# Two-layer transformer stack with attention mixers and mixture-of-experts feed-forward layers

A Trainium2 kernel in Tile, and a series of changes to it. Each change is traced through the code, then its result is given.

`mixer1` and `mixer2` compute the token mixing of two layers over 256 tokens held as two 128-row halves `t`, and each hands an `MoE` object to `run`, which gathers tokens with one-hot matmuls, applies the experts pair by pair and scatters the results back. The matmul operand of `gather` is split into a rounded part `xhi` and a remainder `xlo`, and both are multiplied by `G` into one PSUM group. Most large SBUF tiles come from 24 tags: `slot` pops an index from the queue `empty`, and `free` appends it again. PSUM tiles share one tag with eight buffers. Semaphores and slot releases follow from the tile accesses in code order; most weights arrive by DMA through `chunk`.

## The inputs

The reference program's inputs, by name, type and shape:

~~~text
x: float32 [1, 256, 1024]
positions: int32 [1, 256]
meta_tokens: float32 [16, 1024]
pre_mix_norm: float32 [1, 1024]
w_in: float32 [1, 1024, 1952]
q_norm: float32 [1, 256]
w_uq: float32 [1, 256, 768]
kv_norm: float32 [1, 128]
w_ukv: float32 [1, 128, 1024]
conv_w: float32 [1, 3, 512]
attn_out_norm: float32 [1, 512]
conv_out_norm: float32 [1, 512]
w_out: float32 [1, 1024, 1024]
post_mix_norm: float32 [1, 1024]
pre_ffn_norm: float32 [1, 1024]
w_group_router: float32 [1, 1024, 4]
b_group_router: float32 [1, 4]
w_expert_router: float32 [1, 1024, 32]
b_expert_router: float32 [1, 32]
w_gate: float32 [1, 32, 1024, 256]
w_up: float32 [1, 32, 1024, 256]
w_down: float32 [1, 32, 256, 1024]
w_sh_gate: float32 [1, 1024, 256]
w_sh_up: float32 [1, 1024, 256]
w_sh_down: float32 [1, 256, 1024]
post_ffn_norm: float32 [1, 1024]
attn_norm_g_2: float32 [1, 1024]
w_in_2: float32 [1, 1024, 3072]
da_lambda_q1_2: float32 [1, 64]
da_lambda_k1_2: float32 [1, 64]
da_lambda_q2_2: float32 [1, 64]
da_lambda_k2_2: float32 [1, 64]
da_subln_g_2: float32 [1, 128]
w_out_2: float32 [1, 1024, 1024]
ffn_norm_g_2: float32 [1, 1024]
router_group_w_2: float32 [1, 1024, 4]
router_group_b_2: float32 [1, 4]
router_expert_w_2: float32 [1, 1024, 32]
router_expert_b_2: float32 [1, 32]
expert_w_gate_2: float32 [1, 32, 1024, 512]
expert_w_up_2: float32 [1, 32, 1024, 512]
expert_w_down_2: float32 [1, 32, 512, 1024]
final_norm_g_2: float32 [1024]
~~~

## The kernel

This version passes the check below. Parts that the changes do not touch are left out, as marked.

~~~python
import collections
import math
from contextlib import ExitStack
import numpy as np
import concourse.bass as bass
import concourse.tile as tile
from concourse import mybir
from concourse._compat import with_exitstack
F32 = mybir.dt.float32
F32R = mybir.dt.float32r
BF = mybir.dt.bfloat16
I32 = mybir.dt.int32
U32 = mybir.dt.uint32
AF = mybir.ActivationFunctionType
OP = mybir.AluOpType
AX = mybir.AxisListType
PSUM = bass.MemoryType.PSUM
D = 1024
T = 256
NM = 16
TA = T + NM
EPS = 1e-6
NEG = -1e30
NSLOT = 24
CH = 2048
ZA = 416
C = 64
def _consts():
    p = np.arange(128)
    c = {}
    c["ident"] = np.eye(128)
    c["iota"] = np.broadcast_to(np.arange(256), (128, 256))
    c["pslot"] = p[:, None] + 128.0 * np.arange(16)[None, :]
    c["goff"] = np.broadcast_to(256.0 * np.arange(8), (128, 8))
    c["eoff"] = np.broadcast_to(float(C) * np.arange(32), (128, 32))
    c["gid"] = np.broadcast_to(np.arange(32) // 8, (128, 32))
    c["before"] = (p[:, None] < p[None, :]).astype(float)
    tri = np.where(p[None, :] <= p[:, None], 0.0, NEG)
    c["mask"] = np.concatenate([np.zeros((128, 144)), tri], 1)
    c["freq"] = np.broadcast_to(
        (np.float32(1.0) / np.power(np.float32(10000.0), np.arange(0, 32, 2, dtype=np.float32) / np.float32(32))),
        (128, 16))
    c["mpos"] = (p - 16.0)[:, None]
    dist = np.abs(p[:, None] - p[None, :]).astype(float)
    dist = np.where(p[None, :] // 64 <= p[:, None] // 64, dist, 1e32)
    c["dist"] = np.concatenate([128.0 + p[:, None] - p[None, :], dist], 1)
    c["heads"] = (p[:, None] // 16 == np.arange(512)[None, :] // 64).astype(float)
    rel = np.arange(256)[None, :] - p[:, None]
    for h in range(4):
        g = math.log1p(-2.0 ** (-5.0 - h))
        c[f"dec{h}"] = np.where(rel >= 0, np.exp(g * np.maximum(rel, 0)), 0.0)
    return {k: np.ascontiguousarray(v, np.float32) for k, v in c.items()}
CONST_GROUPS = [["ident", "iota", "pslot", "goff", "eoff", "gid"], ["mask", "freq", "mpos", "before"],
                ["dist", "dec0", "dec1", "dec2", "dec3"], ["heads"]]
SMALL = [("qn", 2), ("kvn", 1), ("aon", 4), ("con", 4), ("cw", 12), ("pmn", 8), ("sub", 1),
         ("gn1", 8), ("an2", 8), ("gn2", 8), ("br1", 40), ("br2", 40)]
def _offsets(items):
    off, r = 0, {}
    for n, w in items:
        r[n] = (off, w)
        off += w
    return r, off
def layout(i):
# ... lines 64 to 77 left out
    o["wukv"] = ukv
    o["wo"] = kt(g("w_out")).reshape(128, 4, CH).transpose(1, 0, 2)
    o["sgu"] = np.concatenate([kt(g("w_sh_gate")), kt(g("w_sh_up"))], 2).reshape(128, 2, CH).transpose(1, 0, 2)
    o["sd"] = kt(g("w_sh_down")).reshape(128, 2048)
    def experts(wg, wu, wd, fw):
        kc = CH // (4 * fw)
        gu = np.concatenate([wg, wu], 2)
        gu = gu.reshape(16, 2, 8 // kc, kc, 128, 2 * fw).transpose(0, 2, 4, 3, 1, 5).reshape(16, 8 // kc, 128, CH)
        dn = wd.reshape(16, 2, fw // 256, 2, 128, 2, 512).transpose(0, 5, 2, 4, 3, 1, 6)
        return gu, dn.reshape(16, fw // 128, 128, CH)
    o["gu1"], o["dn1"] = experts(g("w_gate"), g("w_up"), g("w_down"), 256)
    o["gu2"], o["dn2"] = experts(g("expert_w_gate_2"), g("expert_w_up_2"), g("expert_w_down_2"), 512)
    w = kt(g("w_in_2"))
    nat = lambda a: w[:, :, a:a + 512].reshape(128, 2, CH).transpose(1, 0, 2)
    tr = lambda a: w[:, :, a:a + 512].reshape(128, 8, 2, 2, 128).transpose(2, 0, 3, 1, 4).reshape(2, 128, CH)
    o["wi2"] = np.stack([nat(2560), tr(0), tr(512), nat(1024), tr(1536), nat(2048)])
    o["wo2"] = kt(g("w_out_2")).reshape(128, 4, CH).transpose(1, 0, 2)
    o["wr"] = np.stack([np.concatenate([kt(g(a)), np.zeros((128, 8, 4), np.float32), kt(g(b))], 2).reshape(128, 320)
                        for a, b in (("w_group_router", "w_expert_router"),
                                     ("router_group_w_2", "router_expert_w_2"))])
    o["rows"] = np.stack([g("post_mix_norm"), g("post_ffn_norm"), f["final_norm_g_2"]])
    col = lambda v, n: v.reshape(n, 128).T
    row = lambda v: np.broadcast_to(v.reshape(1, -1), (128, v.size))
    pad = np.full((128, 4), NEG, np.float32)
    sm = {
        "qn": col(g("q_norm"), 2), "kvn": col(g("kv_norm"), 1), "aon": col(g("attn_out_norm"), 4),
        "con": col(g("conv_out_norm"), 4), "cw": g("conv_w").reshape(3, 4, 128).transpose(2, 1, 0).reshape(128, 12),
        "pmn": col(g("pre_mix_norm"), 8), "sub": col(g("da_subln_g_2"), 1),
        "gn1": col(g("pre_ffn_norm"), 8), "an2": col(g("attn_norm_g_2"), 8), "gn2": col(g("ffn_norm_g_2"), 8),
        "br1": np.concatenate([row(g("b_group_router")), pad, row(g("b_expert_router"))], 1),
        "br2": np.concatenate([row(g("router_group_b_2")), pad, row(g("router_expert_b_2"))], 1),
    }
    o["lam"] = np.concatenate([row(g(f"da_lambda_{n}_2")) for n in ("q1", "k1", "q2", "k2")], 1)
    o["small"] = np.concatenate([sm[n] for n, _ in SMALL], 1)
    cs = _consts()
    for n, grp in enumerate(CONST_GROUPS):
        o[f"c{n}"] = np.concatenate([cs[k] for k in grp], 1)
    return {k: np.ascontiguousarray(v) for k, v in o.items()}
class Builder:
    def __init__(self, ctx, tc, a, out):
        self.ctx, self.tc, self.nc, self.a, self.out = ctx, tc, tc.nc, a, out
        self.P = ctx.enter_context(tc.tile_pool(name="keep", bufs=1))
        self.S = ctx.enter_context(tc.tile_pool(name="slots", bufs=1))
        self.empty = collections.deque(range(NSLOT))
        self.held = {}
        self.ready = collections.deque()
        self.T = ctx.enter_context(tc.tile_pool(name="temps", bufs=2))
        self.ps = ctx.enter_context(tc.tile_pool(name="banks", bufs=8, space=PSUM))
        cs = {k: v.shape[1] for k, v in _consts().items()}
        self.coff = [_offsets([(k, cs[k]) for k in grp]) for grp in CONST_GROUPS]
        self.soff, self.sn = _offsets(SMALL)
    def slot(self, shape, name, dt=F32):
        i = self.empty.popleft()
        t = self.S.tile(shape, dt, name=name, tag=f"s{i}")
        self.held[id(t)] = (i, t)
        return t
    def free(self, *tiles):
        for t in tiles:
            self.empty.append(self.held.pop(id(t))[0])
    def bank(self):
        return self.ps.tile([128, 512], F32, name="bank")
    def tmp(self, shape, name, dt=F32, bufs=1):
        return self.T.tile(shape, dt, name=name, bufs=bufs)
    def ahead(self, *aps):
        self.ready.extend([self.load(ap) for ap in aps])
    def chunk(self, ap):
        return self.ready.popleft() if self.ready else self.load(ap)
    def load(self, ap):
        t = self.slot([128, CH], "chunk")
        n = ap.shape[-1]
        self.nc.sync.dma_start(t[:, :n], ap)
        return t
    def const(self, t, n, eng):
        offs, w = self.coff[n]
        eng.dma_start(t[:, :w], self.a[f"c{n}"])
        return {k: t[:, o:o + w] for k, (o, w) in offs.items()}
    def rows(self, first, n):
        t = self.slot([128, n, D], "rows")
        r = self.a["rows"]
        self.nc.sync.dma_start(t, bass.AP(tensor=r.tensor, offset=r.offset + first * D, ap=[[0, 128], [D, n], [1, D]]))
        return t
    def rsqrt(self, v, n):
        r = self.tmp([128, 8], "rs", bufs=4)[:, :n]
        self.nc.gpsimd.tensor_tensor(r, v, self.mhalf[:, :n], op=OP.pow)
        return r
    def rms(self, ss, n, width):
        v = self.tmp([128, 8], "ms", bufs=3)
        self.nc.vector.tensor_scalar(v[:, :n], ss, 1.0 / width, EPS, op0=OP.mult, op1=OP.add)
        return self.rsqrt(v[:, :n], n)
    def sumsq(self, eng, out, x, j):
        if eng == "act":
            self.nc.scalar.activation(j, x, AF.Square, accum_out=out)
        else:
            self.nc.vector.scalar_tensor_tensor(j, x, 1.0, x, op0=OP.mult, op1=OP.mult, accum_out=out)
    def evac(self, n, out, in_, scale=None):
        if n % 2:
            if scale is None:
                self.nc.vector.tensor_copy(out, in_)
            else:
                self.nc.vector.tensor_scalar(out, in_, scale, None, op0=OP.mult)
        else:
            self.nc.scalar.activation(out, in_, AF.Copy, scale=1.0 if scale is None else scale)
    def setup(self):
        nc, P, a = self.nc, self.P, self.a
        self.h = P.tile([128, 2, D], F32, name="h")
# ... lines 183 to 186 left out
        self.k = self.const(P.tile([128, self.coff[0][1]], F32, name="const0"), 0, nc.scalar)
        self.small = P.tile([128, self.sn], F32, name="small")
        nc.scalar.dma_start(self.small, a["small"])
        self.pos = P.tile([128, 2], I32, name="pos")
        nc.scalar.dma_start(self.pos, a["pos"])
        self.s = {k: self.small[:, o:o + w] for k, (o, w) in self.soff.items()}
        self.bef = P.tile([128, 128], BF, name="bef")
        self.onesb = P.tile([128, 128], BF, name="onesb")
        self.ones = P.tile([128, 2], F32, name="ones")
        self.ehalf = P.tile([128, 32], BF, name="ehalf")
        self.GS = P.tile([128, 1024], F32R, name="GS")
        self.mhalf = P.tile([128, 8], F32, name="mhalf")
        nc.gpsimd.memset(self.mhalf, -0.5)
    def late_setup(self, before):
        nc = self.nc
        nc.gpsimd.tensor_copy(self.bef, before)
        nc.gpsimd.tensor_scalar(self.ehalf, self.k["eoff"], 1.0 / 128, None, op0=OP.mult)
        nc.gpsimd.memset(self.onesb, 1.0)
        nc.gpsimd.memset(self.ones, 1.0)
    def squares(self, ss, x, t, junk, halves=(0, 1)):
        for e in halves:
            sl = slice(e * 512, e * 512 + 512)
            self.sumsq("act", ss[:, t, e:e + 1], x[:, t, sl], junk[:, sl])
    def root(self, r, ss, t):
        V = self.nc.vector
        V.tensor_scalar(ss[:, t, 2:3], ss[:, t, 0:1], 1.0 / D, EPS, op0=OP.mult, op1=OP.add)
        V.scalar_tensor_tensor(ss[:, t, 3:4], ss[:, t, 1:2], 1.0 / D, ss[:, t, 2:3], op0=OP.mult, op1=OP.add)
        self.nc.gpsimd.tensor_tensor(r[:, t:t + 1], ss[:, t, 3:4], self.mhalf[:, 0:1], op=OP.pow)
    def norms(self):
        return self.tmp([128, 2, 4], "nss", bufs=3), self.tmp([128, 2], "nr", bufs=3)
    def spread(self, p, r, n=128):
        self.nc.tensor.transpose(p, r.to_broadcast([n, 128]), self.k["ident"][:n, :n])
    def mixer1(self):
        nc, a, s = self.nc, self.a, self.s
        V, A, PE = nc.vector, nc.scalar, nc.tensor
# ... lines 222 to 225 left out
        def sub(shape):
            n = int(np.prod(shape[1:]))
            v = gen[:shape[0], off[0]:off[0] + n]
            off[0] += n
            if len(shape) == 2:
                return v
            names = "abcd"[:len(shape) - 1]
            return v.rearrange(f"p ({' '.join(names)}) -> p {' '.join(names)}",
                               **{c: d for c, d in zip(names[1:], shape[2:])})
# ... lines 235 to 318 left out
        def rope(dst, src, cosb, sinb, n):
            u = ru[:, :32 * n].rearrange("p (a b c) -> p a b c", b=2, c=16)
            v = rv[:, :32 * n].rearrange("p (a b c) -> p a b c", b=2, c=16)
            V.tensor_tensor(u, src, cosb, op=OP.mult)
            V.tensor_tensor(v, src, sinb, op=OP.mult)
            V.tensor_tensor(dst[:, :, 0], u[:, :, 0], v[:, :, 1], op=OP.subtract)
            V.tensor_tensor(dst[:, :, 1], u[:, :, 1], v[:, :, 0], op=OP.add)
# ... lines 326 to 329 left out
        def conv(i, done):
            for j in range(2):
                ck = self.chunk(a["wc"][2 * i + j])
                w = ck.rearrange("p (m k c) -> p m k c", m=2, k=8)
                for m in range(2):
                    p = bank()
                    for k in range(8):
                        PE.matmul(p[:, :258], w[:, m, k], x_(k, NM - 2, TA), start=k == 0, stop=k == 7)
                    done(2 * j + m, p[:, :258])
                self.free(ck)
# ... lines 340 to 412 left out
        P = lambda t, j: P0[:, j] if t == 0 else P1[j // 4][:, j % 4]
# ... lines 414 to 455 left out
        def feat_tot(sq):
            V.tensor_reduce(tot, sq.rearrange("p k t -> p t k"), axis=AX.X, op=OP.add)
# ... lines 458 to 469 left out
        def w_out(t, c, cks):
            pc = [bank(), bank()]
            for e in range(2):
                for k in range(4):
                    PE.matmul(pc[e], mT[:, 4 * c + k, t * 128:t * 128 + 128],
                              cks[k // 2][:, (k % 2) * D + e * 512:(k % 2) * D + e * 512 + 512],
                              start=k == 0, stop=k == 3)
                if c == 0 and t == 0 and e == 0:
                    ra.append(feat_rstd())
            return pc
        pT = self.slot([128, 2, 8, 128], "pT")
        sqa = self.slot([128, 4, T], "sqa")
        def turn_p(t):
            for e in range(2):
                hs = range(4 * e, 4 * e + 4)
                for kb in range(t + 1):
                    p = bank()
                    for j in hs:
                        PE.transpose(p[:, (j % 4) * 128:(j % 4) * 128 + 128],
                                     P(t, j)[:, NM + kb * 128:NM + kb * 128 + 128], id_)
                    self.evac(kb, pT[:, kb, 4 * e:4 * e + 4], p.rearrange("p (a b) -> p a b", b=128))
                src = P0[:, 4 * e:4 * e + 4, 0:NM] if t == 0 else P1[e][:, :, 0:NM]
                A.activation(pm[t][0][:, 64 * e:64 * e + 64].rearrange("p (h m) -> p h m", m=NM), src, AF.Copy)
            p = bank()
            PE.transpose(p[:, 0:128], pm[t][0], id_)
            self.evac(1, pm[t][1], p[:, 0:128])
        def attend(t):
            po = bank()
            for i in range(4):
                PE.matmul(po[:, i * 128:i * 128 + 128], vm[:, i * 128:i * 128 + 128], pm[t][1], start=True, stop=False)
                for e in range(2):
                    j = 2 * i + e
                    o = po[e * 64:e * 64 + 64, i * 128:i * 128 + 128]
                    for kb in range(t + 1):
                        PE.matmul(o, v[:, kb, j * 64:j * 64 + 64], pT[:, kb, j], start=False, stop=kb == t)
            pv = po.rearrange("p (m q) -> p m q", q=128)
            V.tensor_tensor(mT[:, 0:4, t * 128:t * 128 + 128], pv, s["aon"][:, :, None].to_broadcast([128, 4, 128]),
                            op=OP.mult)
            A.activation(sqa[:, :, t * 128:t * 128 + 128], pv, AF.Square)
        feat_tot(u[:, :, 0:T])
        turn_p(0)
        rc = feat_rstd(rx[:, 0:2])
        self.free(u)
        woc = [self.chunk(a["wo"][j]) for j in (2, 3)]
        def conv_out(t):
            for e, p in enumerate(w_out(t, 1, woc)):
                A.activation(mix[:, t, e * 512:e * 512 + 512], p, AF.Copy, scale=rc[:, t:t + 1])
        conv_out(0)
        attend(0)
        turn_p(1)
        self.free(P0, *P1)
        conv_out(1)
        self.free(*woc)
        attend(1)
        feat_tot(sqa)
        self.free(pT, v, cT)
        g1 = self.rows(0, 1)
        woa = [self.chunk(a["wo"][j]) for j in (0, 1)]
        pa = [w_out(t, 0, woa) for t in range(2)]
        self.free(*woa, gen, mT)
        moe = MoE(self, 1)
        ss, r = self.norms()
        def mixed(t):
            for e in range(2):
                me = mix[:, t, e * 512:e * 512 + 512]
                V.scalar_tensor_tensor(me, pa[t][e], ra[0][:, t:t + 1], me, op0=OP.mult, op1=OP.add)
            self.squares(ss, mix, t, moe.xhi[:, t])
            self.root(r, ss, t)
            for e in range(2):
                sl = slice(e * 512, e * 512 + 512)
                V.tensor_tensor(mix[:, t, sl], mix[:, t, sl], g1[:, 0, sl], op=OP.mult)
            for e in range(2):
                sl = slice(e * 512, e * 512 + 512)
                V.scalar_tensor_tensor(h[:, t, sl], mix[:, t, sl], r[:, t:t + 1], h[:, t, sl], op0=OP.mult, op1=OP.add)
        mixed(0)
        moe.turn(0)
        moe.squares(0)
        mixed(1)
        self.free(sqa, mix, g1)
        moe.root(0)
        moe.logits(0)
        moe.shared_in(0)
        moe.pick(0)
        moe.turn(1)
        moe.squares(1)
        moe.root(1)
        moe.logits(1)
        moe.place(0)
        moe.shared_in(1)
        self.free(moe.xT)
        moe.pick(1)
        moe.split(0)
        moe.shared_act(0)
        moe.split(1)
        moe.shared_act(1)
        moe.shared_out(0)
        moe.place(1)
        moe.rest(0)
        moe.rest(1)
        moe.shared_out(1)
        return moe
    def between(self, moe):
        ss, r = self.norms()
        made = {}
        def after(e):
            if e == 0:
                made["rows"], made["xs"], made["junk"] = self.rows(1, 1), self.slot([128, 2, D], "xs"), self.slot(
                    [128, 2, D], "junk")
            sl = slice(e * 512, e * 512 + 512)
            for t in range(2):
                self.squares(ss, moe.acc, t, made["junk"][:, t], (e,))
                self.nc.vector.tensor_tensor(made["xs"][:, t, sl], moe.acc[:, t, sl], made["rows"][:, 0, sl], op=OP.mult)
        self.link = moe.acc, made, ss, r
        return after
    def mixer2(self):
        nc, a, s = self.nc, self.a, self.s
        V, A, PE = nc.vector, nc.scalar, nc.tensor
        id_, h, bank = self.k["ident"], self.h, self.bank
        acc, made, ss, r = self.link
        rows, xs, junk = made["rows"], made["xs"], made["junk"]
        xT = self.slot([128, 8, T], "xT")
        ss2, r2 = self.norms()
        for t in range(2):
            self.root(r, ss, t)
        for t in range(2):
            for e in range(2):
                sl = slice(e * 512, e * 512 + 512)
                V.scalar_tensor_tensor(h[:, t, sl], xs[:, t, sl], r[:, t:t + 1], h[:, t, sl], op0=OP.mult, op1=OP.add)
                p = bank()
                for k in range(4):
                    PE.transpose(p[:, k * 128:k * 128 + 128], h[:, t, e * 512 + k * 128:e * 512 + k * 128 + 128], id_)
                for k in range(4):
                    A.activation(xT[:, 4 * e + k, t * 128:t * 128 + 128], p[:, k * 128:k * 128 + 128], AF.Copy,
                                 scale=s["an2"][:, 4 * e + k:4 * e + k + 1])
        for t in range(2):
            self.squares(ss2, h, t, junk[:, t])
            self.root(r2, ss2, t)
        self.free(acc, rows, xs, junk)
        misc = self.slot([128, 2048], "misc2")
        qz = self.slot([128, 4, 2, T], "qz")
        qrz = self.slot([128, 2, 2, T], "qrz")
        for z in (qz, qrz):
            nc.gpsimd.memset(z[64:128, :, 0], 0.0)
            nc.gpsimd.memset(z[0:64, :, 1], 0.0)
        lam = self.tmp([128, 8], "lam")
        lj = misc[:, 0:64]
# ... lines 616 to 623 left out
        def nat(i, out, f):
            p = [bank(), bank()]
            w = [self.chunk(a["wi2"][i, j]) for j in range(2)]
            for t in range(2):
                for k in range(8):
                    PE.matmul(p[t], xT[:, k, t * 128:t * 128 + 128], w[k // 4][:, k % 4 * 512:k % 4 * 512 + 512],
                              start=k == 0, stop=k == 7)
                A.activation(out[:, t], p[t], f, scale=r2[:, t:t + 1])
            self.free(*w)
        def tra(i, done):
            for j in range(2):
                ck = self.chunk(a["wi2"][i, j])
                w = ck.rearrange("p (m k c) -> p m k c", m=2, k=8)
                for m in range(2):
                    p = bank()
                    for k in range(8):
                        PE.matmul(p[:, :T], w[:, m, k], xT[:, k], start=k == 0, stop=k == 7)
                    done(2 * j + m, p[:, :T])
                self.free(ck)
# ... lines 643 to 651 left out
        def put_q(m, p):
            for e in range(2):
                hf = slice(64 * e, 64 * e + 64)
                V.scalar_tensor_tensor(qz[hf, m, e], p[hf], 0.125, rb[hf], op0=OP.mult, op1=OP.mult)
# ... lines 656 to 660 left out
        P = [self.slot([128, 4, 2, 128], "P0"), self.slot([128, 2, 2, 256], "P1"), self.slot([128, 2, 2, 256], "P1")]
# ... lines 662 to 690 left out
        def put_r(m, p):
            if m < 2:
                for e in range(2):
                    hf = slice(64 * e, 64 * e + 64)
                    V.tensor_tensor(qrz[hf, m, e], p[hf], rb[hf], op=OP.mult)
            else:
                V.scalar_tensor_tensor(krT[:, m - 2], p, 0.125, rb, op0=OP.mult, op1=OP.mult)
# ... lines 698 to 712 left out
        vr = self.slot([128, 2, 512], "vr")
        nat(5, vr, AF.Copy)
        self.free(xT)
        aT = [self.slot([128, 1, 4, 128], "aT0"), self.slot([128, 2, 4, 128], "aT1")]
        o = [self.slot([128, 2, 512], "o"), self.slot([128, 2, 512], "o")]
        mT = self.slot([128, 8, T], "mT")
        ssh = misc[:, 96:112].rearrange("p (c t j) -> p c t j", c=2, t=2)
        po = {}
        heads = lambda x: x.rearrange("p (j e) -> p j e", e=128)
        def normed(c, t):
            oc = o[c][:, t]
            A.activation(oc, po[c, t], AF.Square)
            V.tensor_reduce(ssh[:, c, t], heads(oc), axis=AX.X, op=OP.add)
            r = self.rms(ssh[:, c, t], 4, 128)
            V.tensor_tensor(heads(oc), heads(po[c, t]), r[:, :, None].to_broadcast([128, 4, 128]), op=OP.mult)
            if c:
                V.tensor_tensor(oc, oc, gs[:, t], op=OP.mult)
        def turned(c, t):
            p = bank()
            for j in range(4):
                PE.transpose(p[:, j * 128:j * 128 + 128], o[c][:, t, j * 128:j * 128 + 128], id_)
            A.activation(mT[:, 4 * c:4 * c + 4, t * 128:t * 128 + 128], p.rearrange("p (j q) -> p j q", q=128), AF.Copy,
                         scale=1.0 if c else lam[:, 5:6])
        for t in range(2):
            po[1, t] = bank()
            for j in range(4):
                sl = slice(j * 128, j * 128 + 128)
                PE.matmul(po[1, t][:, sl], s0[:, j, t * 128:t * 128 + 128], vr[:, 0, sl], start=True, stop=t == 0)
                if t:
                    PE.matmul(po[1, t][:, sl], s1[:, j], vr[:, 1, sl], start=False, stop=True)
            normed(1, t)
        for t in range(2):
            for kb in range(t + 1):
                p = bank()
                for j in range(4):
                    PE.transpose(p[:, j * 128:j * 128 + 128], pt(t, j)[:, 0, kb * 128:kb * 128 + 128], id_)
                A.activation(aT[t][:, kb], p.rearrange("p (j q) -> p j q", q=128), AF.Copy)
            po[0, t] = bank()
            for j in range(4):
                sl = slice(j * 128, j * 128 + 128)
                for kb in range(t + 1):
                    PE.matmul(po[0, t][:, sl], aT[t][:, kb, j], v[:, kb, sl], start=kb == 0, stop=kb == t)
            normed(0, t)
        self.free(*P, *aT, v, vr, s0, s1, gs, misc)
        moe = MoE(self, 2)
        wo = {c: [self.chunk(a["wo2"][2 * c + j]) for j in range(2)] for c in (1, 0)}
        pw = {}
        def w_out(t, c, halves=(0, 1)):
            for e in halves:
                if c == 1:
                    pw[t, e] = bank()
                for k in range(4):
                    PE.matmul(pw[t, e], mT[:, 4 * c + k, t * 128:t * 128 + 128],
                              wo[c][k // 2][:, (k % 2) * D + e * 512:(k % 2) * D + e * 512 + 512],
                              start=c == 1 and k == 0, stop=c == 0 and k == 3)
        def added(t, e):
            he = h[:, t, e * 512:e * 512 + 512]
            V.tensor_tensor(he, he, pw[t, e], op=OP.add)
            moe.squares(t, (e,))
        turned(1, 0)
        turned(1, 1)
        w_out(0, 1)
        turned(0, 0)
        w_out(0, 0)
        turned(0, 1)
        self.free(*o)
        added(0, 0)
        added(0, 1)
        w_out(1, 1)
        moe.turn(0)
        moe.root(0)
        w_out(1, 0, (0,))
        moe.logits(0)
        w_out(1, 0, (1,))
        self.free(*wo[1], *wo[0], mT)
        moe.split(0)
        moe.pick(0)
        added(1, 0)
        added(1, 1)
        moe.turn(1)
        moe.root(1)
        moe.place(0)
        moe.rest(0)
        moe.logits(1)
        moe.split(1)
        moe.pick(1)
        moe.place(1)
        moe.rest(1)
        self.free(moe.xT)
        return moe
    def ending(self):
        ss, r = self.norms()
        made = {}
        def after(e):
            if e == 0:
                made["rows"], made["out"] = self.rows(2, 1), self.slot([128, 2, D], "out")
            for t in range(2):
                self.squares(ss, self.h, t, made["out"][:, t], (e,))
        self.link = made, ss, r
        return after
    def final(self):
        nc, V = self.nc, self.nc.vector
        h = self.h
        made, ss, r = self.link
        grow, o = made["rows"][:, 0], made["out"]
        for t in range(2):
            self.root(r, ss, t)
        for t in range(2):
            for e in range(2):
                sl = slice(e * 512, e * 512 + 512)
                V.scalar_tensor_tensor(o[:, t, sl], h[:, t, sl], r[:, t:t + 1], grow[:, sl], op0=OP.mult, op1=OP.mult)
                (nc.sync, nc.scalar)[e].dma_start(self.out[t * 128:t * 128 + 128, sl], o[:, t, sl])
class MoE:
    def __init__(self, b, n):
        self.b, self.n = b, n
        self.FW = 256 if n == 1 else 512
        self.FC = self.FW // 128
        self.xhi = b.slot([128, 2, D], "xhi", F32R)
        self.xlo = b.slot([128, 2, D], "xlo", F32R)
        self.xT = b.slot([128, 8, T], "xT")
        misc = b.slot([128, 2048], "misc")
        self.misc = misc
        self.Rc, self.Wc, self.E = (misc[:, i * 512:i * 512 + 512] for i in range(3))
        self.off = 1536
        self.hids = b.slot([128, 4, 512], "hids")
        self.acc = b.slot([128, 2, D], "acc") if n == 1 else b.h
        self.wr = self.Wc[:, 0:320].rearrange("p (k c) -> p k c", c=40)
        b.nc.sync.dma_start(self.Wc[:, 0:320], b.a["wr"][n - 1])
        self.pl = b.bank()
        self.pr = b.bank()
        self.ss, self.r = b.norms()
        self.lg = self.part(2, 40)
        self.mk = self.part(32)
        self.el = self.part(32)
        self.M = self.part(2, 2, 32)
        self.ov = self.part(32)
        self.rank = self.part(2, 32)
        self.g8 = self.part(2, 8)
        self.top = self.part(2, 8)
        self.gi = self.part(8).bitcast(U32)
        self.idx = self.part(2, 8).bitcast(U32)
        self.Mb = self.part(2, 16).bitcast(BF)
        self.slot = self.part(2, 2)
        self.sgs = self.part(8, 2, 2)
        self.G = b.GS[:, 0:512].rearrange("p (t s) -> p t s", t=2)
        self.pg = {}
    def part(self, *shape):
        n = int(np.prod(shape))
        v = self.misc[:, self.off:self.off + n]
        self.off += n
        if len(shape) == 1:
            return v
        names = "abc"[:len(shape)]
        return v.rearrange(f"p ({' '.join(names)}) -> p {' '.join(names)}", **dict(zip(names[1:], shape[1:])))
    def squares(self, t, halves=(0, 1)):
        self.b.squares(self.ss, self.b.h, t, self.xhi[:, t], halves)
    def root(self, t):
        self.b.root(self.r, self.ss, t)
    def turn(self, t, halves=(0, 1)):
        b = self.b
        g = b.s[f"gn{self.n}"]
        for j in halves:
            p = b.bank()
            for k in range(4):
                b.nc.tensor.transpose(p[:, k * 128:k * 128 + 128],
                                      b.h[:, t, (4 * j + k) * 128:(4 * j + k) * 128 + 128], b.k["ident"])
            b.nc.vector.tensor_tensor(self.xT[:, 4 * j:4 * j + 4, t * 128:t * 128 + 128],
                                      p.rearrange("p (k t) -> p k t", t=128),
                                      g[:, 4 * j:4 * j + 4, None].to_broadcast([128, 4, 128]), op=OP.mult)
    def logits(self, t):
        b = self.b
        p = self.pl[:, t * 40:t * 40 + 40]
        for k in range(8):
            b.nc.tensor.matmul(p, self.xT[:, k, t * 128:t * 128 + 128], self.wr[:, k], start=k == 0, stop=k == 7)
        b.nc.vector.scalar_tensor_tensor(self.lg[:, t], p, self.r[:, t:t + 1], b.s[f"br{self.n}"],
                                         op0=OP.mult, op1=OP.add)
    def pick(self, t):
        b = self.b
        V, PE = b.nc.vector, b.nc.tensor
        lg, g8, gi, idx = self.lg[:, t], self.g8[:, t], self.gi, self.idx[:, t]
        V.max(g8, lg[:, 0:8])
        V.max_index(gi, g8, lg[:, 0:8])
        V.tensor_tensor(self.mk, b.k["gid"], gi[:, 0:1].to_broadcast([128, 32]), op=OP.not_equal)
        V.scalar_tensor_tensor(self.el, self.mk, NEG, lg[:, 8:40], op0=OP.mult, op1=OP.add)
        V.max(self.top[:, t], self.el)
        V.max_index(idx, self.top[:, t], self.el)
        V.tensor_tensor(self.M[:, t], b.k["iota"][:, None, 0:32].to_broadcast([128, 2, 32]),
                        idx[:, 0:2, None].to_broadcast([128, 2, 32]), op=OP.is_equal)
        V.tensor_tensor(self.Mb[:, t], self.M[:, t, 0], self.M[:, t, 1], op=OP.add)
        R = self.pr[:, t * 32:t * 32 + 32]
        PE.matmul(R, b.onesb, b.ehalf, start=True, stop=False)
        if t:
            PE.matmul(R, b.onesb, self.Mb[:, 0], start=False, stop=False)
        PE.matmul(R, b.bef, self.Mb[:, t], start=False, stop=True)
    def place(self, t):
        b = self.b
        V = b.nc.vector
        R = self.pr[:, t * 32:t * 32 + 32]
        V.scalar_tensor_tensor(self.ov, R, float(-C), b.k["eoff"], op0=OP.add, op1=OP.is_ge)
        V.scalar_tensor_tensor(self.ov, self.ov, 1e6, R, op0=OP.mult, op1=OP.add)
        for a in range(2):
            V.scalar_tensor_tensor(self.mk, self.M[:, t, a], 1.0, self.ov, op0=OP.mult, op1=OP.mult,
                                   accum_out=self.slot[:, t, a:a + 1])
        self.onehot(t, self.slot[:, t])
        V.tensor_tensor(self.rank[:, t], R, b.k["eoff"], op=OP.subtract)
    def onehot(self, t, s):
        V, io = self.b.nc.vector, self.b.k["iota"]
        E = self.E[:, t * 256:t * 256 + 256]
        V.tensor_scalar(E, io, s[:, 0:1], None, op0=OP.is_equal)
        V.scalar_tensor_tensor(self.G[:, t], io, s[:, 1:2], E, op0=OP.is_equal, op1=OP.add)
    def split(self, t):
        b = self.b
        for e in range(2):
            sl = slice(e * 512, e * 512 + 512)
            b.nc.scalar.activation(self.xhi[:, t, sl], b.h[:, t, sl], AF.Copy, scale=self.r[:, t:t + 1])
    def rest(self, t):
        b = self.b
        for e in range(2):
            sl = slice(e * 512, e * 512 + 512)
            b.nc.vector.scalar_tensor_tensor(self.xlo[:, t, sl], b.h[:, t, sl], self.r[:, t:t + 1],
                                             self.xhi[:, t, sl].bitcast(F32), op0=OP.mult, op1=OP.subtract)
    def shared_in(self, t):
        b = self.b
        if t == 0:
            self.sgu = [b.chunk(b.a["sgu"][j]) for j in range(2)]
        self.pg[t] = b.bank()
        for k in range(8):
            b.nc.tensor.matmul(self.pg[t], self.xT[:, k, t * 128:t * 128 + 128],
                               self.sgu[k // 4][:, (k % 4) * 512:(k % 4) * 512 + 512], start=k == 0, stop=k == 7)
        if t:
            b.free(*self.sgu)
    def shared_act(self, t):
        b = self.b
        hs, r = self.hids[:, t, 0:256], self.r[:, t:t + 1]
        b.nc.scalar.activation(hs, self.pg[t][:, 0:256], AF.Silu, scale=r)
        b.nc.vector.scalar_tensor_tensor(hs, self.pg[t][:, 256:512], r, hs, op0=OP.mult, op1=OP.mult)
    def shared_out(self, t):
        b = self.b
        hs, hT = self.hids[:, t, 0:256], self.hids[:, t, 256:512]
        if t == 0:
            self.sdn = b.chunk(b.a["sd"])
        p = b.bank()
        for f in range(2):
            b.nc.tensor.transpose(p[:, f * 128:f * 128 + 128], hs[:, f * 128:f * 128 + 128], b.k["ident"])
        b.nc.scalar.activation(hT, p[:, 0:256], AF.Copy)
        for e in range(2):
            p = b.bank()
            for f in range(2):
                b.nc.tensor.matmul(p, hT[:, f * 128:f * 128 + 128],
                                   self.sdn[:, f * D + e * 512:f * D + e * 512 + 512], start=f == 0, stop=f == 1)
            b.nc.scalar.activation(self.acc[:, t, e * 512:e * 512 + 512], p, AF.Copy)
        if t:
            b.free(self.sdn)
    def weights(self):
        b = self.b
        V, A, PE = b.nc.vector, b.nc.scalar, b.nc.tensor
        for t in range(2):
            PE.matmul(self.pr[:, 64:96], b.onesb, self.Mb[:, t], start=t == 0, stop=t == 1)
        V.tensor_tensor(self.sgs, self.slot[:, None].to_broadcast([128, 8, 2, 2]),
                        b.k["goff"][:, :, None, None].to_broadcast([128, 8, 2, 2]), op=OP.subtract)
        cnt = b.tmp([128, 1], "cnt")
        V.tensor_reduce(cnt, self.pr[:, 64:96], axis=AX.X, op=OP.max)
# ... lines 975 to 990 left out
    def run(self, after):
        b, n = self.b, self.n
        nc, tc, a = b.nc, b.tc, b.a
        V, A, PE = nc.vector, nc.scalar, nc.tensor
        id_, kc, bank, tmp = b.k["ident"], b.k, b.bank, b.tmp
        FW, FC = self.FW, self.FC
        gu_d, dn_d = a[f"gu{n}"], a[f"dn{n}"]
        kpc = CH // (4 * FW)
        xhi, xlo, hids, acc, G = self.xhi, self.xlo, self.hids, self.acc, self.G
        Rc, Wc, E, M, rank, slot = self.Rc, self.Wc, self.E, self.M, self.rank, self.slot
        def slots(again):
# ... lines 1002 to 1005 left out
            if again:
                V.tensor_scalar(b1, rank, 0.0, 1e6, op0=OP.is_lt, op1=OP.mult)
                V.tensor_tensor(b0, b0, b1, op=OP.add)
            V.tensor_tensor(b0, b0, kc["eoff"][:, None, :].to_broadcast([128, 2, 32]), op=OP.add)
            V.tensor_tensor(prod, M, b0[:, :, None, :].to_broadcast([128, 2, 2, 32]), op=OP.mult)
            V.tensor_reduce(slot, prod, axis=AX.X, op=OP.add)
            V.tensor_tensor(self.sgs, slot[:, None].to_broadcast([128, 8, 2, 2]),
                            kc["goff"][:, :, None, None].to_broadcast([128, 8, 2, 2]), op=OP.subtract)
        def slot_rows(src, dst):
            p = bank()
            for t in range(2):
                for e in range(2):
                    b.spread(p[:, e * T + t * 128:e * T + t * 128 + 128], src[:, t, e:e + 1])
            A.activation(dst, p, AF.Copy)
        def onehot(g):
            for t in range(2):
                self.onehot(t, self.sgs[:, g, t])
        def gather():
            xe = b.slot([128, 8, 256], "xe")
            for j in range(4):
                p = bank()
                for k in (2 * j, 2 * j + 1):
                    o = p[:, (k % 2) * 256:(k % 2) * 256 + 256]
                    for x in (xhi, xlo):
                        for t in range(2):
                            PE.matmul(o, x[:, t, k * 128:k * 128 + 128], G[:, t], start=t == 0 and x is xhi,
                                      stop=t == 1 and x is xlo)
                gain = b.s[f"gn{n}"][:, 2 * j:2 * j + 2]
                if j % 2:
                    V.tensor_tensor(xe[:, 2 * j:2 * j + 2], p.rearrange("p (a b) -> p a b", b=256),
                                    gain[:, :, None].to_broadcast([128, 2, 256]), op=OP.mult)
                else:
                    for k in range(2):
                        A.activation(xe[:, 2 * j + k], p[:, k * 256:k * 256 + 256], AF.Copy, scale=gain[:, k:k + 1])
            return xe
        def gate_up(xe, pair, load, done):
            g = [bank() for _ in range(FW // 256)]
            pp = pair % 2
            for k in range(8):
                if k % kpc == 0:
                    ck = load(gu_d[pair, k // kpc])
                    c = ck.rearrange("p (k e f) -> p k e f", e=2, f=2 * FW)
                for i in range(FW // 256):
                    for e in range(2):
                        PE.matmul(g[i][e * 64:e * 64 + 64],
                                  xe[:, k, pp * 128 + e * 64:pp * 128 + e * 64 + 64],
                                  c[:, k % kpc, e, i * 512:i * 512 + 512], start=k == 0, stop=k == 7)
                if k % kpc == kpc - 1:
                    done(ck)
            hid = hids[:, pp, :FW]
            up = g[0][:, 256:512] if FW == 256 else g[1]
            A.activation(hid, g[0][:, :FW], AF.Silu)
            V.tensor_tensor(hid, hid, up, op=OP.mult)
            return hid
        def hid_t(hid, pair):
            hT = hids[:, 2 + pair % 2, :FW]
            p = bank()
            for f in range(FC):
                PE.transpose(p[:, f * 128:f * 128 + 128], hid[:, f * 128:f * 128 + 128], id_)
            A.activation(hT, p[:, :FW], AF.Copy)
            return hT
        def down(pair, hT, load, done, first=None):
            S = b.GS[:, 512 + (pair % 2) * 256:768 + (pair % 2) * 256]
# ... lines 1069 to 1074 left out
            for i in range(2):
                y = bank()
                for q in range(FC // 2):
                    ck = load(dn_d[pair, i * (FC // 2) + q])
                    if first and i and q == FC // 2 - 1:
                        first(S, ys)
# ... lines 1081 to 1090 left out
        def scatter(S, ys, halves=(0, 1)):
            for e in halves:
                for t in range(2):
                    p = bank()
                    for i in range(2):
                        PE.matmul(p, S[:, t * 128:t * 128 + 128], ys[:, i, e], start=i == 0, stop=i == 1)
                    o = acc[:, t, e * 512:e * 512 + 512]
                    V.tensor_tensor(o, o, p, op=OP.add)
                if e:
                    b.free(ys)
        def experts(load, done, main=False):
            xe = {0: gather()}
            if main:
# ... lines 1104 to 1125 left out
        def overflow():
# ... lines 1127 to 1130 left out
            loads = [0]
            def load_over(ap):
                t = ov[loads[0] % 2]
                loads[0] += 1
                nc.gpsimd.dma_start(t, ap)
                return t
# ... lines 1137 to 1154 left out
        def first(S, ys):
            scatter(S, ys, (0,))
            after(0)
# ... lines 1158 to 1178 left out
def store(self):
    self.nc.scalar.dma_start(self.out.rearrange("(t p) d -> p t d", p=128), self.h)
Builder.store = store
def kernel(**inputs):
# ... lines 1183 to 1186 left out
    for name, v in layout(inputs).items():
        arrays[f"in_{name}_dram"] = v
        a[name] = nc.dram_tensor(f"in_{name}_dram", v.shape, mybir.dt.from_np(v.dtype), kind="ExternalInput").ap()
    out = nc.dram_tensor("out_0_dram", (T, D), F32, kind="ExternalOutput").ap()
# ... lines 1191 to 1195 left out
~~~

## The check

Each version is built for the chip and then run in the instruction-level simulator with its race detector on. The run must end, and the outputs must be finite and agree with the reference within bounds. A version can fail by a data race (a PSUM bank conflict among them), a semaphore race, a deadlock, NaN or inf, wrong values, a read of memory that it has not written, or a refusal by the build. The simulator fills memory that was never written with NaN and refuses most reads of bytes that still belong to an earlier tile. Tile gives a tile its slot at its first write; tiles of one tag take their slots in the order in which the code first writes them, while other ready work may be reordered; a deadlock over slots is found when the kernel is built.

## Change 1, to the kernel above

This one passes the check and is taken as given; a later change starts from it.

~~~diff
--- before.py
+++ after.py
@@ -138,11 +138,7 @@
         return self.ps.tile([128, 512], F32, name="bank")
     def tmp(self, shape, name, dt=F32, bufs=1):
         return self.T.tile(shape, dt, name=name, bufs=bufs)
-    def ahead(self, *aps):
-        self.ready.extend([self.load(ap) for ap in aps])
     def chunk(self, ap):
-        return self.ready.popleft() if self.ready else self.load(ap)
-    def load(self, ap):
         t = self.slot([128, CH], "chunk")
         n = ap.shape[-1]
         self.nc.sync.dma_start(t[:, :n], ap)
@@ -523,7 +519,7 @@
         attend(1)
         feat_tot(sqa)
         self.free(pT, v, cT)
-        g1 = self.rows(0, 1)
+        g1 = self.rows(0, 2)
         woa = [self.chunk(a["wo"][j]) for j in (0, 1)]
         pa = [w_out(t, 0, woa) for t in range(2)]
         self.free(*woa, gen, mT)
@@ -545,7 +541,6 @@
         moe.turn(0)
         moe.squares(0)
         mixed(1)
-        self.free(sqa, mix, g1)
         moe.root(0)
         moe.logits(0)
         moe.shared_in(0)
@@ -556,7 +551,6 @@
         moe.logits(1)
         moe.place(0)
         moe.shared_in(1)
-        self.free(moe.xT)
         moe.pick(1)
         moe.split(0)
         moe.shared_act(0)
@@ -775,7 +769,6 @@
         turned(0, 0)
         w_out(0, 0)
         turned(0, 1)
-        self.free(*o)
         added(0, 0)
         added(0, 1)
         w_out(1, 1)
@@ -784,7 +777,7 @@
         w_out(1, 0, (0,))
         moe.logits(0)
         w_out(1, 0, (1,))
-        self.free(*wo[1], *wo[0], mT)
+        self.free(*wo[1], *wo[0])
         moe.split(0)
         moe.pick(0)
         added(1, 0)
~~~

## Change 2, on top of change 1

~~~diff
--- before.py
+++ after.py
@@ -95,7 +95,8 @@
     o["wr"] = np.stack([np.concatenate([kt(g(a)), np.zeros((128, 8, 4), np.float32), kt(g(b))], 2).reshape(128, 320)
                         for a, b in (("w_group_router", "w_expert_router"),
                                      ("router_group_w_2", "router_expert_w_2"))])
-    o["rows"] = np.stack([g("post_mix_norm"), g("post_ffn_norm"), f["final_norm_g_2"]])
+    o["rows"] = np.stack([g("post_mix_norm"), g("pre_ffn_norm"), g("post_ffn_norm"), g("ffn_norm_g_2"),
+                          f["final_norm_g_2"]])
     col = lambda v, n: v.reshape(n, 128).T
     row = lambda v: np.broadcast_to(v.reshape(1, -1), (128, v.size))
     pad = np.full((128, 4), NEG, np.float32)
@@ -120,7 +121,6 @@
         self.S = ctx.enter_context(tc.tile_pool(name="slots", bufs=1))
         self.empty = collections.deque(range(NSLOT))
         self.held = {}
-        self.ready = collections.deque()
         self.T = ctx.enter_context(tc.tile_pool(name="temps", bufs=2))
         self.ps = ctx.enter_context(tc.tile_pool(name="banks", bufs=8, space=PSUM))
         cs = {k: v.shape[1] for k, v in _consts().items()}
@@ -523,13 +523,13 @@
         woa = [self.chunk(a["wo"][j]) for j in (0, 1)]
         pa = [w_out(t, 0, woa) for t in range(2)]
         self.free(*woa, gen, mT)
-        moe = MoE(self, 1)
+        moe = MoE(self, 1, g1[:, 1])
         ss, r = self.norms()
         def mixed(t):
             for e in range(2):
                 me = mix[:, t, e * 512:e * 512 + 512]
                 V.scalar_tensor_tensor(me, pa[t][e], ra[0][:, t:t + 1], me, op0=OP.mult, op1=OP.add)
-            self.squares(ss, mix, t, moe.xhi[:, t])
+            self.squares(ss, mix, t, moe.xg[:, t])
             self.root(r, ss, t)
             for e in range(2):
                 sl = slice(e * 512, e * 512 + 512)
@@ -558,16 +558,16 @@
         moe.shared_act(1)
         moe.shared_out(0)
         moe.place(1)
-        moe.rest(0)
         moe.rest(1)
         moe.shared_out(1)
+        self.free(mix, sqa, g1, moe.xg, moe.xT)
         return moe
     def between(self, moe):
         ss, r = self.norms()
         made = {}
         def after(e):
             if e == 0:
-                made["rows"], made["xs"], made["junk"] = self.rows(1, 1), self.slot([128, 2, D], "xs"), self.slot(
+                made["rows"], made["xs"], made["junk"] = self.rows(2, 1), self.slot([128, 2, D], "xs"), self.slot(
                     [128, 2, D], "junk")
             sl = slice(e * 512, e * 512 + 512)
             for t in range(2):
@@ -748,7 +748,8 @@
                     PE.matmul(po[0, t][:, sl], aT[t][:, kb, j], v[:, kb, sl], start=kb == 0, stop=kb == t)
             normed(0, t)
         self.free(*P, *aT, v, vr, s0, s1, gs, misc)
-        moe = MoE(self, 2)
+        rows = self.rows(3, 1)
+        moe = MoE(self, 2, rows[:, 0])
         wo = {c: [self.chunk(a["wo2"][2 * c + j]) for j in range(2)] for c in (1, 0)}
         pw = {}
         def w_out(t, c, halves=(0, 1)):
@@ -785,20 +786,19 @@
         moe.turn(1)
         moe.root(1)
         moe.place(0)
-        moe.rest(0)
         moe.logits(1)
         moe.split(1)
         moe.pick(1)
         moe.place(1)
         moe.rest(1)
-        self.free(moe.xT)
+        self.free(mT, rows, *o, moe.xg, moe.xT)
         return moe
     def ending(self):
         ss, r = self.norms()
         made = {}
         def after(e):
             if e == 0:
-                made["rows"], made["out"] = self.rows(2, 1), self.slot([128, 2, D], "out")
+                made["rows"], made["out"] = self.rows(4, 1), self.slot([128, 2, D], "out")
             for t in range(2):
                 self.squares(ss, self.h, t, made["out"][:, t], (e,))
         self.link = made, ss, r
@@ -816,10 +816,11 @@
                 V.scalar_tensor_tensor(o[:, t, sl], h[:, t, sl], r[:, t:t + 1], grow[:, sl], op0=OP.mult, op1=OP.mult)
                 (nc.sync, nc.scalar)[e].dma_start(self.out[t * 128:t * 128 + 128, sl], o[:, t, sl])
 class MoE:
-    def __init__(self, b, n):
-        self.b, self.n = b, n
+    def __init__(self, b, n, grow):
+        self.b, self.n, self.grow = b, n, grow
         self.FW = 256 if n == 1 else 512
         self.FC = self.FW // 128
+        self.xg = b.slot([128, 2, D], "xg")
         self.xhi = b.slot([128, 2, D], "xhi", F32R)
         self.xlo = b.slot([128, 2, D], "xlo", F32R)
         self.xT = b.slot([128, 8, T], "xT")
@@ -917,12 +918,21 @@
         b = self.b
         for e in range(2):
             sl = slice(e * 512, e * 512 + 512)
-            b.nc.scalar.activation(self.xhi[:, t, sl], b.h[:, t, sl], AF.Copy, scale=self.r[:, t:t + 1])
+            b.nc.gpsimd.tensor_tensor(self.xg[:, t, sl], b.h[:, t, sl], self.grow[:, sl], op=OP.mult)
+        for e in range(2):
+            sl = slice(e * 512, e * 512 + 512)
+            x, hi, lo = self.xg[:, t, sl], self.xhi[:, t, sl], self.xlo[:, t, sl]
+            if t == 0:
+                b.nc.scalar.activation(x, x, AF.Copy, scale=self.r[:, t:t + 1])
+                b.nc.scalar.activation(hi, x, AF.Copy)
+                b.nc.gpsimd.tensor_tensor(lo, x, hi.bitcast(F32), op=OP.subtract)
+            else:
+                b.nc.scalar.activation(hi, x, AF.Copy, scale=self.r[:, t:t + 1])
     def rest(self, t):
         b = self.b
         for e in range(2):
             sl = slice(e * 512, e * 512 + 512)
-            b.nc.vector.scalar_tensor_tensor(self.xlo[:, t, sl], b.h[:, t, sl], self.r[:, t:t + 1],
+            b.nc.vector.scalar_tensor_tensor(self.xlo[:, t, sl], self.xg[:, t, sl], self.r[:, t:t + 1],
                                              self.xhi[:, t, sl].bitcast(F32), op0=OP.mult, op1=OP.subtract)
     def shared_in(self, t):
         b = self.b
@@ -1023,13 +1033,7 @@
                         for t in range(2):
                             PE.matmul(o, x[:, t, k * 128:k * 128 + 128], G[:, t], start=t == 0 and x is xhi,
                                       stop=t == 1 and x is xlo)
-                gain = b.s[f"gn{n}"][:, 2 * j:2 * j + 2]
-                if j % 2:
-                    V.tensor_tensor(xe[:, 2 * j:2 * j + 2], p.rearrange("p (a b) -> p a b", b=256),
-                                    gain[:, :, None].to_broadcast([128, 2, 256]), op=OP.mult)
-                else:
-                    for k in range(2):
-                        A.activation(xe[:, 2 * j + k], p[:, k * 256:k * 256 + 256], AF.Copy, scale=gain[:, k:k + 1])
+                b.evac(j, xe[:, 2 * j:2 * j + 2], p.rearrange("p (a b) -> p a b", b=256))
             return xe
         def gate_up(xe, pair, load, done):
             g = [bank() for _ in range(FW // 256)]
~~~

The change applies the FFN gain on `h` into a new tile `xg` instead of in `gather`, has `split(0)` produce `xlo[:, 0]`, and adds several frees at the ends of the mixers. Two things are to be checked: whether `xhi` plus `xlo` equals the normed, gained row exactly once for both `t`, and whether `empty` holds an index at every `slot` call.

`split(t)` first writes `h * grow` to `xg[:, t]` on GpSimd. For `t == 0` an activation scales that half by `r` in place, a second copies it to `xhi`, and GpSimd writes `xlo` as `x` minus `hi`. For `t = 1`, `xhi` is `xg * r`, and `rest(1)` writes `xg * r - xhi` from an unscaled `xg`. Both mixers call `rest` only with 1, so each half sums to `h * grow * r`. Rows 1 and 3 are the gains of `gn1` and `gn2`, and `gather` no longer applies one. `rows(2, 1)` and `rows(4, 1)` follow the shifted stack.

Let W be the count held once `woc` is taken. From there to `shared_in(0)`, `mixer1` frees 5, 3 and 4 tiles and takes `g1`, two `woa`, seven MoE tiles and two `sgu`: 12 against 12, so W again, which already fitted. Its closing free returns five.

In `mixer2`, after `mT`, 11 tiles are freed, and `rows`, six MoE tiles and four chunks taken: 11. Six go back at the end, so both calls of `run` start with fewer held than in the version it starts from.

Verdict: it passes the check.

Result: the version passed the check.

## Change 3, on top of change 2

~~~diff
--- before.py
+++ after.py
@@ -786,12 +786,13 @@
         moe.turn(1)
         moe.root(1)
         moe.place(0)
+        moe.rest(0)
         moe.logits(1)
         moe.split(1)
         moe.pick(1)
         moe.place(1)
         moe.rest(1)
-        self.free(mT, rows, *o, moe.xg, moe.xT)
+        self.free(moe.xT)
         return moe
     def ending(self):
         ss, r = self.norms()
~~~

The change adds a `moe.rest(0)` call in `mixer2` and narrows the closing free there to `moe.xT` alone. Two things are to be checked: whether `xg[:, 0]` still lacks the factor `r` when `rest(0)` multiplies it in to write `xlo[:, 0]`, and whether `empty` suffices for later `slot` calls while `mT`, `rows`, `o` and `moe.xg` stay held.

`split(0)` stands before `place(0)` in `mixer2`. It writes `h * grow` to `xg[:, 0]`, and then `b.nc.scalar.activation(x, x, AF.Copy, scale=self.r[:, t:t + 1])` overwrites that half in place with N = `h * grow * r`. `xhi` takes a copy of N, and GpSimd writes N minus `xhi` to `xlo`. The pair sums to N.

The added `rest(0)` comes later and is ordered behind those writes by its accesses to the same tiles. It computes `xg * r - xhi`, which is now N·r minus `xhi`, and replaces `xlo[:, 0]`. `gather` adds both parts, so tokens 0 to 127 enter the experts as N·r, with the norm factor applied twice. Half 1 is right, because `split(1)` leaves `xg` unscaled. Routing is untouched, since `logits` reads `xT`.

At the end `mT`, `rows`, two `o` and `xg` stay held beside `xhi`, `xlo`, `misc` and `hids`: nine. `ending` takes two, which leaves 13 of 24, so slots do not stop the build. The first 128 output rows carry expert results computed from wrongly scaled inputs.

Verdict: it gives wrong values.

Result: the version gave wrong values.

~~~text
output 0 (1, 256, 1024): relative error 6.309e-01 (under 2e-2 is asked for); farthest at (0, 36, 1009): -17.204402923583984 for 17.341442108154297
~~~

## Change 4, to the kernel above

~~~diff
--- before.py
+++ after.py
@@ -775,7 +775,6 @@
         turned(0, 0)
         w_out(0, 0)
         turned(0, 1)
-        self.free(*o)
         added(0, 0)
         added(0, 1)
         w_out(1, 1)
@@ -784,7 +783,7 @@
         w_out(1, 0, (0,))
         moe.logits(0)
         w_out(1, 0, (1,))
-        self.free(*wo[1], *wo[0], mT)
+        self.free(*wo[1], *wo[0])
         moe.split(0)
         moe.pick(0)
         added(1, 0)
~~~

The change removes the frees of the two `o` tiles and of `mT` from `mixer2`, so that their slot indices stay held to the end. Two things are to be checked: whether the tags handed to later tiles give a release order free of circular waits, and whether `empty` covers every `slot` call in the second layer's `run` and in `ending`.

In `mixer2` an index returns to `empty` only through `free`. In `mixer2`, `self.free(*P, *aT, v, vr, s0, s1, gs, misc)` follows the last `normed`, `self.free(*wo[1], *wo[0])` follows the last `w_out`, and `self.free(moe.xT)` follows `logits(1)`. Each tile's accessors thus stand ahead of the first write of the next tile on its tag. Without the dropped frees three indices are never appended, and later tiles take other tags from the same queue, each released by earlier instructions. `o` and `mT` get no successor, so no write waits on them and no circle can close.

When `mT` is taken, the printed frees name 11 tiles, which with both `o` and `mT` makes 14. The 11 return. `MoE(self, 2)` takes five, because its `acc` is `b.h`, and `wo` takes four: 12.

After `wo` and `moe.xT` return, seven stay held, and `ending` adds `rows` and `out`: nine. Fifteen indices serve `xe`, the current `ck` and `ys`. The first layer's `run` works beside eight: `xhi`, `xlo`, `misc`, `hids`, `acc`, `rows`, `xs` and `junk`.

Verdict: it passes the check.

Result: the version passed the check.
